# A change to a kernel

A Trainium2 kernel in Tile. Each change is traced through the code before it is run; then its result is given, and at the end why.

## The inputs

From the reference program:

~~~python
D_MODEL = 1024
BATCH = 1
SEQ = 512
DEPTH = 2
D_MIX = D_MODEL
HEAD_DIM = 64
DIFF_HEADS = D_MIX // 256
DIFF_QK_DIM = HEAD_DIM
DIFF_V_DIM = 2 * HEAD_DIM
DSA_HEADS = D_MIX // 256
DSA_DIM = HEAD_DIM
IDX_HEADS = D_MIX // 128
IDX_DIM = HEAD_DIM
FOX_HEADS = D_MIX // 256
FOX_DIM = HEAD_DIM
DIFF_WIDTH = DIFF_HEADS * DIFF_V_DIM
DSA_WIDTH = DSA_HEADS * DSA_DIM
FOX_WIDTH = FOX_HEADS * FOX_DIM
DSA_TOPK_MAX = 256
Q_BLOCK = 128
ROPE_THETA = 10000.0
LN_EPS = 1e-5
SUBLN_EPS = 1e-5
NEG_INF = -1e30
DEEPNORM_ALPHA = (2 * DEPTH) ** 0.25
DEEPNORM_BETA = (8 * DEPTH) ** -0.25
IDX_WEIGHT_SCALE = (IDX_HEADS * IDX_DIM) ** -0.5
VALUE_COLS = ('diff_v', 'dsa_v', 'fox_v')
IN_WIDTH = sum(n for _, n in IN_SPLITS)
GRID_W = 64
CTX_LEN = 256
N_MIXERS = 3
N_HEADS = 16
N_KV_HEADS = 4
HEAD_DIM_2 = D_MODEL // N_HEADS
Q_PER_KV = N_HEADS // N_KV_HEADS
QKV_DIM = (N_HEADS + 2 * N_KV_HEADS) * HEAD_DIM_2
ATTN_SCALE = HEAD_DIM_2 ** -0.5
BLOCK_Q = 128
WINDOW = 128
def setup_inputs(seed=0):
    out = dict(first_inputs(seed))
    for name, value in second_inputs(seed + 1).items():
        if name != "x":
            out[name + "_2"] = value
    return out
def setup_inputs(seed=0):
    import zlib
    import numpy as np
    out = dict(_drawn_inputs(seed))
    spreads = {}
    factors = {'b_f': 36.799,
     'lam_q1': 3.129,
     'lam_k1': 3.135,
     'lam_q2': 3.63,
     'g_subln': 8.0,
     'g_attn_2': 6.941,
     'sink_a_2': 8.0,
     'gq_b_2': 8.0,
     'gk_b_2': 8.0,
     'b_group_2': 4.978,
     'b_router_2': 7.699}
    for name, (base, spread) in spreads.items():
        noise = np.random.default_rng([zlib.crc32(name.encode()), seed]).standard_normal(out[name].shape)
        drawn = base * np.exp(spread * noise) if base else spread * noise
        out[name] = __import__('jax').numpy.asarray(drawn.astype(out[name].dtype))
    for name, factor in factors.items():
        out[name] = (out[name] * factor).astype(out[name].dtype)
    return out
~~~

## The kernel

This version passes the check below. Parts that the changes do not touch are left out, as marked.

~~~python
import math
from contextlib import ExitStack, nullcontext
import numpy as np
import concourse.bass as bass
import concourse.tile as tile
from concourse import mybir
from concourse.bass import ds
from concourse.masks import make_identity
F32 = mybir.dt.float32
F32R = mybir.dt.float32r
BF = mybir.dt.bfloat16
I32 = mybir.dt.int32
AF = mybir.ActivationFunctionType
ALU = mybir.AluOpType
AX = mybir.AxisListType
ET = mybir.EngineType
PSUM = bass.MemoryType.PSUM
DRAM = bass.MemoryType.DRAM
P = 128
S = 512
CT = 256
D = 1024
NT = S // P
NE = 32
FH = 512
NL = 2
# ... lines 27 to 30 left out
ALPHA = float((2 * NL) ** 0.25)
CAP = 96
SPC = NE * CAP // P
NPG = 11
NW = 4
LOOK = 4
BACK = 400
BG1 = 2
BG2 = 2
BIG = 1.0e6
C_DQ, C_DK, C_DV, C_SQ, C_SK, C_SV, C_IQ, C_IK, C_IW, C_FQ, C_FK, C_FV, C_FF, C_GT = (
    0, 512, 1024, 1536, 1792, 1856, 1920, 2432, 2496, 2504, 2760, 3016, 3272, 3276)
def host_tables():
    f32 = np.float32
    t = np.arange(S)
# ... lines 46 to 63 left out
class WStream:
# ... lines 65 to 67 left out
        self.tiles = []
# ... lines 69 to 72 left out
    def ahead(self, n):
        while len(self.tiles) < min(len(self.specs), self.used + n) and len(self.tiles) != self.stop:
            self.tiles.append(self.k.load_granule(*self.specs[len(self.tiles)][1:]))
# ... lines 76 to 81 left out
        self.tiles[self.used] = None
        self.used += 1
        return t
    def stop_after(self, key):
        self.stop = max(i for i, x in enumerate(self.specs) if x[0] == key) + 1
class Kernel:
    def __init__(self, nc, tc, ctx, a):
        self.nc, self.tc, self.a = nc, tc, a
        pool = lambda n, **k: ctx.enter_context(tc.tile_pool(name=n, bufs=1, **k))
        self.cp = pool("cp")
        self.wk = pool("wk")
        self.pg = pool("pgs")
        self.ps = ExitStack()
        ctx.enter_context(self.ps)
# ... lines 96 to 101 stand in the diff
        self.consts()
    def w4(self, name="w4", dt=F32, shape=(P, 1024)):
        return self.wk.tile(list(shape), dt, name=name, tag="w4", bufs=4)
    def w2(self, name="w2", dt=F32, shape=(P, 512)):
        return self.wk.tile(list(shape), dt, name=name, tag="w2", bufs=6)
    def pt(self, which, name, dt=F32):
        return self.wk.tile([P, 1536], dt, name=name, tag=which, bufs=2)
    def raw(self):
        return self.wk.tile([P, 4, 256], F32, name="raw", tag="raw", bufs=3)
    def sm(self, n, name="sm", dt=F32):
        if n <= 16:
            return self.wk.tile([P, n], dt, name=name, tag="sm", bufs=32)
        return self.wk.tile([P, n], dt, name=name, tag="sml", bufs=12)
    def page(self, shape, dt=F32, name="pg"):
        assert int(np.prod(shape)) <= 2048
        return self.pg.tile([P] + list(shape), dt, name=name, tag="pg", bufs=NPG)
    def wpage(self, shape, dt, name):
        return self.pg.tile([P] + list(shape), dt, name=name, tag="W", bufs=NW)
# ... lines 120 to 123 left out
    def mm(self):
        if not self.alone or not self.wide:
            return self.pp.tile([P, 512], F32, name="mm", tag="mm", bufs=1 if self.wide else 2)
        if self.other is None:
            t = self.sc()
            self.other = t[:, 512:]
            return t[:, :512]
        t, self.other = self.other, None
        return t
    def sc(self):
        return self.pp.tile([P, 1024], F32, name="sc", tag="sc", bufs=2)
    def sc2(self, n):
        if not self.wide:
            return [self.pp.tile([P, 512], F32, name="sc", tag="sc", bufs=3)[:, :n] for _ in range(2)]
        t = self.sc()
        return [t[:, 512 * m:512 * m + n] for m in range(2)]
    def set_alone(self, on):
        self.alone, self.other = on, None
    def av(self):
        return self.pp.tile([P, 512], F32, name="av", tag="av", bufs=1)
    def ta(self):
        return self.pp.tile([P, 512], F32, name="ta", tag="ta", bufs=2)
    def consts(self):
        nc, cp, a = self.nc, self.cp, self.a
        self.ident = cp.tile([P, P], F32, name="ident")
# ... lines 149 to 156 left out
        nc.gpsimd.affine_select(self.trib, self.onesb, pattern=[[1, P]], base=-1, channel_multiplier=-1,
                                compare_op=ALU.is_ge, fill=0.0)
        self.trif = cp.tile([P, P], F32, name="trif")
        nc.gpsimd.affine_select(self.trif, self.onesf, pattern=[[1, P]], base=0, channel_multiplier=-1,
                                compare_op=ALU.is_ge, fill=0.0)
# ... lines 162 to 164 left out
        nc.gpsimd.affine_select(self.maskf, z, pattern=[[-1, P]], base=0, channel_multiplier=1,
                                compare_op=ALU.is_ge, fill=NEG)
# ... lines 167 to 169 left out
        nc.gpsimd.affine_select(ml, z, pattern=[[1, P]], base=0, channel_multiplier=-1,
                                compare_op=ALU.is_ge, fill=NEG)
        self.maskl = cp.tile([P, P], BF, name="maskl")
        nc.vector.tensor_copy(self.maskl, ml)
        self.io = cp.tile([P, P], F32, name="io")
        nc.gpsimd.iota(self.io, pattern=[[1, P]], base=0, channel_multiplier=0, allow_small_or_imprecise_dtypes=True)
# ... lines 176 to 181 left out
        nc.gpsimd.iota(rid, pattern=[[0, 1]], base=0, channel_multiplier=1, allow_small_or_imprecise_dtypes=True)
# ... lines 183 to 194 left out
        self.nc.gpsimd.tensor_tensor(out, in_, self.nhalf.to_broadcast([P, n]), op=ALU.pow)
    def touch(self, t, late):
        self.nc.gpsimd.tensor_copy(t[0:1, 0:1], late[0:1, 0:1])
    def after(self, box):
        return self.tc.issue_after(box["last"].ins) if box else nullcontext()
# ... lines 200 to 203 left out
    def bg(self, n):
        pri = self.tc.cur_priority
        self.tc.cur_priority = pri + BACK
        while n > 0 and self.back:
            try:
                next(self.back[0])
                n -= 1
            except StopIteration:
                self.back.pop(0)
        self.tc.cur_priority = pri
# ... lines 214 to 219 stand in the diff
        hi = g[:, 0, :, :n]
        nc.scalar.copy(hi, rw[:, :, :n])
        (nc.vector if eng else nc.gpsimd).tensor_tensor(g[:, 1, :, :n], rw[:, :, :n], hi.bitcast(F32), op=ALU.subtract)
        return g
    def plan_w(self, key, w, cols, both=False):
        for kh in range(2):
            parts, o = [], 0
            for c0, wd in cols:
                parts.append((w[kh * 512:(kh + 1) * 512, c0:c0 + wd].rearrange("(k p) c -> p k c", p=P), 0, P, o, wd))
                o += wd
            self.ws.plan(key, parts, o, both and kh)
    def gran_mm(self, ps, xh, xl, sl, g, kh, c0, n, first, last):
# ... lines 232 to 237 left out
    def chunk_units(self, key, xh, xl, ntl, n, consume, gate=None, fine=False):
        gs = [self.ws.take(key) for _ in range(2)]
        for u in range(ntl // 2):
# ... lines 241 to 248 left out
            late = consume(u, ps)
# ... lines 250 to 253 left out
        for _ in self.chunk_units(*args):
            self.bg(4)
    def col_units(self, key, xh, xl, ntok, consume, gate=None):
        nc = self.nc
        gs = [self.ws.take(key) for _ in range(2)]
        for h in range(2):
# ... lines 260 to 267 left out
            late = consume(h, ps)
# ... lines 269 to 272 left out
        for _ in self.col_units(*args):
            self.bg(4)
    def pipeline(self, units, fill=None, bg=2, ada=0):
# ... lines 276 to 293 left out
    def split_evac(self, hi, lo, ps, scale=None):
# ... lines 295 to 301 left out
    def alloc_T(self, n, name):
        if n == CT:
            return [self.page([8, n], F32R, name=name) for _ in range(2)]
        return [Pair(*(self.page([4, n], F32R, name=name) for _ in range(2))) for _ in range(2)]
# ... lines 306 to 315 left out
    def stack(self, srcs, u, hi, lo, scale=None):
# ... lines 317 to 325 left out
    def rope(self, ps, u, nh, out, dup=False):
# ... lines 327 to 352 left out
        nm = self.sm(2, "nm")
# ... lines 354 to 372 left out
        ps = self.mm()
# ... lines 374 to 379 left out
        W = self.a["w_in"][l]
# ... lines 381 to 390 left out
        for nme, base in (("dq", C_DQ), ("dk", C_DK), ("dv", C_DV), ("gt", C_GT)):
# ... lines 392 to 425 left out
        def rope_units(key, dst, p0, scl, gate=None):
# ... lines 427 to 432 left out
        def gate_units(cs, gm, gate=None):
# ... lines 434 to 526 left out
        st = {"done": -1}
# ... lines 528 to 552 left out
        xT = None if last else self.alloc_T(S, "xT")
# ... lines 554 to 585 left out
                        end["last"] = nc.tensor.matmul(av[64 * m:64 * m + 64, j, :], value_of(j, m, kb),
                                                       w["pt"][:, m, kb, :], start=(kb == 0), stop=(kb == i),
                                                       tile_position=(0, 64 * m))
# ... lines 589 to 612 left out
        ps = self.out_mm(wos, mT[0], mT[1], t)
        r = rr[t // 2][:, t % 2, hf * 512:(hf + 1) * 512]
        self.nc.vector.scalar_tensor_tensor(r, r, ALPHA, ps, op0=ALU.mult, op1=ALU.add)
    def layer_norm(self, t, r, gb, xT):
        nc = self.nc
        st = self.sm(12, "st").rearrange("p (a b) -> p a b", b=6)
# ... lines 619 to 658 left out
                    nc.tensor.matmul(av[:, h, :], w["pt"][:, kb, :], vp[:, kb, h * P:(h + 1) * P],
                                     start=(kb == 0), stop=(kb == i))
# ... lines 661 to 695 left out
        ps = self.ta()
# ... lines 697 to 703 left out
        hi = self.w2("ch", F32R)
        lo = self.w2("cl", F32R)
# ... lines 706 to 715 left out
    def ada_prep(self):
        nc, a = self.nc, self.a
        cs = self.sm(16, "cs").rearrange("p (k r) -> p k r", r=2)
# ... lines 719 to 726 left out
    def ada_steps(self):
        nc, a = self.nc, self.a
        order = [(l, g, hh) for l in range(NL) for g in range(12) for hh in range(2)]
        tiles = {}
        def load(n):
            if n >= len(order) or n >= self.ada_end:
                return
            l, g, hh = order[n]
            w = a["w_ada_2"][l].rearrange("(p k) c -> p k c", k=8)
            c0 = g * 512 + hh * 256
            tiles[n] = []
            for kh in range(2):
                t = self.w4("ada", F32, (P, 4, 256))
                nc.sync.dma_start(t, w[:, 4 * kh:4 * kh + 4, c0:c0 + 256])
                tiles[n].append(t)
        def finish(l, g, s, b):
            cs = slice(g * 512, g * 512 + 512)
            ps = self.mm()[0:2, :]
            nc.tensor.matmul(ps, self.fr[:, 0:2], s, start=True, stop=True)
            nc.vector.tensor_tensor(b, ps, b, op=ALU.add)
            nc.gpsimd.dma_start(self.mods[l][0:2, cs], b)
        fin = None
        for n, (l, g, hh) in enumerate(order):
# ... lines 750 to 758 left out
            ps = self.mm()[:, :256]
# ... lines 760 to 763 left out
            nc.scalar.copy(s[:, hh * 256:hh * 256 + 256], ps)
            if fin:
                fin()
                fin = None
            if hh == 1:
                fin = lambda l=l, g=g, s=s, b=b: finish(l, g, s, b)
            yield
# ... lines 771 to 777 stand in the diff
        else:
            pgx = self.page([2, D], F32, name="mod")
            m = [pgx[:, x, :] for x in range(2)]
        for x in range(2):
            if late is not None:
                self.touch(m[x], late)
            self.mod_row(m[x], l, r, i + 1 - x)
        gt = self.pt("pt", "gain")[:, :D]
# ... lines 786 to 792 stand in the diff
        ss = self.sm(1, "ss")
        nc.scalar.activation(junk, x, AF.Square, accum_out=ss)
        ve = self.sm(1, "ve")
        nc.vector.tensor_scalar(ve, ss, 1.0 / D, 1e-6, op0=ALU.mult, op1=ALU.add)
# ... lines 797 to 808 stand in the diff
            for c in range(4):
                for kh in range(2):
                    parts = []
                    for e in range(2):
                        r0 = kh * 512 + e * 256
                        parts.append((Wo[r0:r0 + 256, 256 * c:256 * c + 256].rearrange("(k p) c -> p k c", p=64),
                                      64 * e, 64 * e + 64, 0, 256))
                    self.ws.plan(key, parts, 256, kh)
# ... lines 817 to 819 left out
        def q(r, cs):
# ... lines 821 to 858 left out
        nc.vector.tensor_reduce(ss, sq, axis=AX.X, op=ALU.add)
# ... lines 860 to 865 left out
    def kv_units(self, l, r, xT, ntl, kc, vv, fine=False):
        nc = self.nc
        ctx = r == 1
        off = 512 if ctx else 0
        def use_k(u, ps):
            kt = self.w2("kt").rearrange("p (t d) -> p t d", t=2)
            src = ps
            if l == 1:
                kn = kt if ctx else self.w2("kn").rearrange("p (t d) -> p t d", t=2)
                self.qk_norm(ps, 4, self.gk, kn)
                src = kn
            if not ctx:
                for tt in range(2):
                    self.rope2(src[:, tt, :], 2 * u + tt, 4, kt[:, tt, :].rearrange("p (h d) -> p h d", d=64))
            elif l == 0:
                nc.scalar.copy(kt, ps)
            return lambda: self.stack([kt[:, :, 0:128], kt[:, :, 128:256]], u, kc[0][:, :, off:], kc[1][:, :, off:], None)
        def use_v(u, ps):
            o = 4 if ctx else 0
            nc.scalar.copy(vv[:, o + 2 * u:o + 2 * u + 2, :], ps)
        yield from self.chunk_units((l, "k", r), xT[0], xT[1], ntl, 256, use_k, None, fine)
        yield from self.chunk_units((l, "v", r), xT[0], xT[1], ntl, 256, use_v, None, fine)
    def q_units(self, l, cs, xT, raw, fine=False):
        nc = self.nc
        for c in cs:
            rw = raw(c)
            def use(u, ps, rw=rw):
                src = ps
                if l == 1:
                    src = self.w2("qn").rearrange("p (t d) -> p t d", t=2)
                    self.qk_norm(ps, 4, self.gq, src)
                for tt in range(2):
                    nc.scalar.copy(rw[:, 2 * u + tt], src[:, tt, :].rearrange("p (e h d) -> p h e d", e=2, d=64))
            yield from self.chunk_units((l, "q", 0, c), xT[0], xT[1], NT, 256, use, None, fine)
# ... lines 900 to 931 left out
    def attend(self, c, j, i, qp, lat, kc, vv, box, avs, ns, end, done):
        nc = self.nc
        G = c // 2
# ... lines 935 to 991 left out
                    end["last"] = nc.tensor.matmul(box["av"][64 * e:64 * e + 64, x, :], vv[:, kb, g * 64:(g + 1) * 64],
                                                   w["pt"][:, e * nb + b, :], start=(b == 0), stop=(b == nb - 1),
                                                   tile_position=(0, 64 * e))
# ... lines 995 to 998 left out
        ps = self.out_mm(wos, mT[0], mT[1], t)
# ... lines 1000 to 1003 left out
        for _ in range(n):
# ... lines 1005 to 1007 left out
    def block2_attn(self, l, raw, first, kc, vv, more):
        nc, a = self.nc, self.a
        halves = [[None, None], [None, None]]
# ... lines 1011 to 1015 left out
        def store(c, j, n, sl):
            G, k = c // 2, 2 * (c % 2) + j
            def f(av):
# ... lines 1019 to 1022 left out
                hi, lo = halves[0][G], halves[1][G]
# ... lines 1024 to 1042 left out
        rr, wos, st = [None] * 2, [], {"done": -1}
# ... lines 1044 to 1052 left out
        def out(t):
            if t == 0:
                wos.extend(self.ws.take((l, "wo", 0)) for _ in range(4))
                st["gt"] = self.w4("gta")
                self.mod_row(st["gt"], l, 0, 2)
            if t % 2 == 0:
                rr[t // 2] = self.page([2, D], F32, name="rr")
                self.touch(rr[t // 2][:, 0, :], prep[3, 1][0][0][:, 0, :].bitcast(F32))
                nc.sync.dma_start(rr[t // 2], self.xs[t * P:(t + 2) * P, :].rearrange("(t p) d -> p t d", p=P))
            self.out2(t, 0, mT, wos, st["gt"], rr[t // 2][:, t % 2, 0:512])
        def fill():
            subs = [(c, j) for c in range(4) for j in range(2)]
# ... lines 1065 to 1070 stand in the diff
                    make(*subs[nxt])
                    nxt += 1
                if x >= 24 and t < NT and st["done"] >= t:
                    out(t)
# ... lines 1075 to 1080 left out
        wos2 = [self.ws.take((l, "wo", 0)) for _ in range(4)]
# ... lines 1082 to 1108 left out
    def ctx_out(self, l, mT):
        nc, a = self.nc, self.a
        xt = [self.w4("xc") for _ in range(2)]
# ... lines 1112 to 1114 left out
        for hf in range(2):
            gt = self.w2("gtc")
# ... lines 1117 to 1140 left out
        self.eid = self.cp.tile([P, 6, 2], F32, name="eid", tag="eid")
        self.pie = self.cp.tile([P, 6, 2], F32, name="pie", tag="pie")
        self.base = self.cp.tile([P, NE], F32, name="base", tag="base")
        nc.gpsimd.iota(self.base, pattern=[[CAP, NE]], base=0, channel_multiplier=0, allow_small_or_imprecise_dtypes=True)
        self.ixs = self.cp.tile([P, 2 * SPC], F32, name="ixs", tag="ixs")
# ... lines 1146 to 1149 left out
        ts = nc.vector.tensor_scalar
        si = self.sm(2, "si", I32)
        sp = self.sm(4, "sp", I32)
# ... lines 1153 to 1170 left out
    def ffn_in(self, l, r, t, xt, xstore):
        nc, a = self.nc, self.a
        tt, ts, stt = nc.vector.tensor_tensor, nc.vector.tensor_scalar, nc.vector.scalar_tensor_tensor
# ... lines 1174 to 1179 left out
        else:
            pgx = self.page([2, D], F32, name="hf")
            h, hT = pgx[:, 0, :], pgx[:, 1, :]
# ... lines 1183 to 1185 left out
        if hT is None:
            hT = self.pt("pt", "hfT")[:, :D]
        hT = hT.rearrange("p (k c) -> p k c", c=P)
# ... lines 1189 to 1194 left out
        ps = self.ta()[:, :40]
# ... lines 1196 to 1198 left out
        tt(lg, ps, self.br, op=ALU.add)
# ... lines 1200 to 1213 left out
        ef = self.eid[:, t, :]
# ... lines 1215 to 1222 left out
        tt(Ob, O[0], O[1], op=ALU.add)
        stt(dn, e2, 1.0, gs, op0=ALU.add, op1=ALU.mult)
# ... lines 1225 to 1228 left out
        nc.tensor.matmul(pf[:, 0:NE], self.trib, Ob, start=True, stop=True)
        nc.tensor.matmul(pf[:, NE:], self.onesb, Ob, start=True, stop=True)
        pos, jk, slot, big = self.sm(32, "pos"), self.sm(32, "jk"), self.sm(2, "slot"), self.sm(2, "big")
        tt(pos, self.base, pf[:, 0:NE], op=ALU.add)
        tt(self.base, self.base, pf[:, NE:], op=ALU.add)
        for j in range(2):
            stt(jk, O[j], 1.0, pos, op0=ALU.mult, op1=ALU.mult, accum_out=slot[:, j:j + 1])
        pie = self.pie[:, t, :]
        stt(pie, ef, -float(CAP), slot, op0=ALU.mult, op1=ALU.add)
        ts(big, pie, float(CAP), BIG, op0=ALU.is_ge, op1=ALU.mult)
        tt(slot, slot, big, op=ALU.add)
        yield
# ... lines 1241 to 1253 stand in the diff
        T = nt * P
        NOV = min(31, 2 * T // P + (2 * T) // (4 * CAP) + 1)
        wg, wu, wd = a["w_gate_2"][l], a["w_up_2"][l], a["w_down_2"][l]
        order = iter([(nm, e, w, h) for e in range(NE) for nm, w in (("g", wg), ("u", wu), ("d", wd)) for h in range(2)])
        pgs, seq = {}, [0]
        tt, ts, stt = nc.vector.tensor_tensor, nc.vector.tensor_scalar, nc.vector.scalar_tensor_tensor
        red = nc.vector.tensor_reduce
        B = lambda ap, sh: ap.to_broadcast([P] + list(sh))
        def load(n):
            for _ in range(n):
                nx = next(order, None)
                if nx is None:
                    return
                nm, e, w, h = nx
                if seq[0] % (NPG + NW) < NPG:
                    t = self.page([2048], F32, name="we")
                else:
                    t = self.wpage([2048], F32, "we")
                if seq[0] < NPG + NW:
                    self.touch(t, late[0 if seq[0] < NPG else 1])
                seq[0] += 1
                nc.sync.dma_start(t, w[e].rearrange("(p k) f -> p (k f)", p=P)[:, h * 2048:(h + 1) * 2048])
                pgs[nm, e, h] = t
        def gather(x, col):
# ... lines 1278 to 1285 stand in the diff
            hT = self.pt("p", "hT")[:, :D].rearrange("p (k c) -> p k c", c=P)
            for hb in range(2):
                tr = self.ta().rearrange("p (k c) -> p k c", c=P)
                for j in range(4):
                    nc.tensor.transpose(tr[:, j, :], xt[:, hb * 4 + j::8], self.ident)
                nc.vector.tensor_copy(hT[:, hb * 4:hb * 4 + 4, :], tr)
            return hT
        def project(nm, ps, hT, units, ks):
            for k in ks:
                for (c0, w, e) in units:
                    wt = pgs[nm, e, k // 4].rearrange("p (k f) -> p k f", k=4)
                    nc.tensor.matmul(ps[c0:c0 + w, :], hT[:, k, c0:c0 + w], wt[:, k % 4, :], start=(k == 0),
                                     stop=(k == 7), tile_position=pos_(w, c0))
        def gated(gu):
            s = self.w2("s")
            nc.scalar.activation(s, gu[0], AF.Silu)
            tt(s, s, gu[1], op=ALU.mult)
            return s
        def turn_s(s):
            tr = self.ta().rearrange("p (k c) -> p k c", c=P)
            for j in range(4):
                nc.tensor.transpose(tr[:, j, :], s[:, j::4], self.ident)
# ... lines 1308 to 1314 stand in the diff
                for j in range(4):
                    for (c0, w, e) in units:
# ... lines 1317 to 1329 stand in the diff
        xts = [self.w4(f"xg{i}") for i in range(2)]
        for x_ in xts:
# ... lines 1332 to 1338 stand in the diff
        cmx = self.sm(1, "cmx")
        cmi = self.cp.tile([P, 1], I32, name="cmi", tag="cmi")
        tt(cnt, self.base, eb, op=ALU.subtract)
        red(cmx, cnt, axis=AX.X, op=ALU.max)
        nc.vector.tensor_copy(cmi, cmx)
        load(NPG + NW)
        units = [[(c0, 32, (q * P + c0) // CAP) for c0 in range(0, P, 32)] for q in range(SPC)]
        for q in range(2):
            gather(xts[q], ixx[:, q:q + 1])
        hT = turn(xts[0])
        gu = self.sc2(512)
        at = 0
        for q in range(SPC):
            more = q + 1 < SPC
            project("g", gu[0], hT, units[q], range(at, 8))
            if more:
                hTn = turn(xts[(q + 1) % 2])
                if q + 2 < SPC:
                    gather(xts[q % 2], ixx[:, q + 2:q + 3])
            project("u", gu[1], hT, units[q], range(8))
            s = gated(gu)
            if more:
                gun = self.sc2(512)
            early = more and all(("g", u[2], 1) in pgs for u in units[q + 1])
            if early:
                project("g", gun[0], hTn, units[q + 1], range(0, 2))
            aT = turn_s(s)
# ... lines 1366 to 1452 stand in the diff
        self.xcs = self.dp.tile([CT, D], F32, name="xcs")
        self.hd = self.dp.tile([S + CT, D], F32, name="hd")
        self.yb = self.dp.tile([2 * (S + CT), D], F32, name="yb")
        self.mods = [self.dp.tile([2, 6 * D], F32, name=f"mods{l}") for l in range(NL)]
        self.tok = self.cp.tile([P, 6, 2], F32, name="tok")
        nc.gpsimd.iota(self.tok, pattern=[[2 * P, 6], [1, 2]], base=1, channel_multiplier=2,
                       allow_small_or_imprecise_dtypes=True)
# ... lines 1460 to 1463 left out
        xT = self.alloc_T(S, "xT")
# ... lines 1465 to 1470 left out
        for l in range(NL):
            self.ada_end = 24 * (l + 1)
            xT = self.block1_layer(l, xT, l == NL - 1)
            if upto == l + 1:
                return self.dump(self.xs)
        self.ada_end = 48
        for _ in self.adag:
# ... lines 1478 to 1480 left out
        self.gq = self.cp.tile([P, 64], F32, name="gq")
        self.gk = self.cp.tile([P, 64], F32, name="gk")
        nc.gpsimd.dma_start(self.gq, a["gq_b_2"][0].partition_broadcast(P))
        nc.gpsimd.dma_start(self.gk, a["gk_b_2"][0].partition_broadcast(P))
# ... lines 1485 to 1493 stand in the diff
            self.pend = f
        def emit(gen):
            for _ in gen:
                pass
        self.psum(True)
        kc, vv = kvt()
        self.moe_setup(0)
        m = self.mod_pair(0, 1, 0, a["g_attn_2"][0], True)
        cT = self.alloc_T(CT, "cT")
        for t in range(2):
            xt = self.pt("p", "xt")[:, :D]
# ... lines 1505 to 1512 left out
        xT = self.alloc_T(S, "xT")
        for t in range(NT):
            xt = self.pt("p", "xt")[:, :D]
# ... lines 1516 to 1518 left out
        pgs = []
        def raw(c):
            if c // 2 == len(pgs):
                pgs.append(self.page([2, NT, 2, 2, 64], F32, name="qraw"))
            return pgs[c // 2][:, c % 2]
        def begin(raw):
            rot = self.q_rope(raw(0))
            return self.q_prep(raw(0), rot, 0), rot
        def proj():
            yield from self.q_units(0, range(1), xT, raw, True)
            yield from self.kv_units(0, 0, xT, NT, kc, vv, True)
            yield from self.q_units(0, range(1, 4), xT, raw, True)
        self.pipeline(self.ctx_units(0, kc, vv, qm), proj())
        self.flush()
        self.ws.stop_after((0, "wo", 0))
        late = self.block2_attn(0, raw, begin(raw), kc, vv, self.ctx_out(0, qm))
        if upto == 3:
            return self.dump(self.xs)
# ... lines 1537 to 1549 stand in the diff
            return self.dump(self.xs)
        kc, vv = kvt()
        self.moe_setup(1)
        raws = {}
        def raw1(c):
# ... lines 1555 to 1566 stand in the diff
        def beg1(r, late):
            if not gf:
                gf[0] = self.w4("gfin")
                self.touch(gf[0], late)
                nc.sync.dma_start(gf[0], a["g_final_2"].partition_broadcast(P))
        def fin1(r, t, xt, xr):
            j = self.pt("pt", "junk")[:, :D]
            rs = self.rms(xt, j)
            nc.vector.scalar_tensor_tensor(xt, xt, rs, gf[0], op0=ALU.mult, op1=ALU.mult)
            nc.sync.dma_start(a["out"][0, t * P:(t + 1) * P, :], xt)
        self.moe(1, late, beg1, fin1)
# ... lines 1578 to 1604 left out
~~~

## The check

Each version is built for the chip and then run in the instruction-level simulator with its race detector on. The run must end, and the outputs must be finite and agree with the reference within bounds. A version can fail by a data race, a semaphore race, a deadlock, NaN or inf, wrong values, a read of memory that it has not written, or a refusal by the build. The simulator fills memory that was never written with NaN and refuses most reads of bytes that still belong to an earlier tile. Tile gives a tile its slot at its first write; tiles of one tag take their slots in the order in which the code first writes them, while other ready work may be reordered; a deadlock over slots is found when the kernel is built.

## Change 1, to the kernel above

~~~diff
--- before.py
+++ after.py
@@ -96,6 +96,7 @@
         self.psum(False)
         self.dp = pool("dp", space=DRAM)
         self.back = []
+        self.hold = []
         self.pend = None
         self.alone, self.other = True, None
         self.ws = WStream(self)
@@ -214,6 +215,8 @@
     def load_granule(self, parts, n, eng):
         nc = self.nc
         rw = self.raw()
+        if self.hold:
+            self.touch(rw[:, 0, :], self.hold.pop())
         for src, p0, p1, o, wd in parts:
             nc.sync.dma_start(rw[p0:p1, :, o:o + wd], src)
         g = self.wpage([2, 4, 256], F32R, "W")
@@ -771,7 +774,7 @@
         fin()
     def mod_row(self, dst, l, r, i):
         self.nc.sync.dma_start(dst, self.mods[l][r:r + 1, i * D:(i + 1) * D].rearrange("o d -> (o d)").partition_broadcast(P))
-    def mod_pair(self, l, r, i, g, small=False, late=None):
+    def mod_pair(self, l, r, i, g, small=False, late=None, defer=False):
         nc = self.nc
         if small:
             m = [self.w4("mod") for _ in range(2)]
@@ -786,7 +789,10 @@
         if late is not None:
             self.touch(gt, late)
         nc.sync.dma_start(gt, g.partition_broadcast(P))
-        nc.vector.scalar_tensor_tensor(m[0], m[0], 1.0, gt, op0=ALU.add, op1=ALU.mult)
+        fold = lambda: nc.vector.scalar_tensor_tensor(m[0], m[0], 1.0, gt, op0=ALU.add, op1=ALU.mult)
+        if defer:
+            return m, fold
+        fold()
         return m
     def rms(self, x, junk):
         nc = self.nc
@@ -797,12 +803,12 @@
         r = self.sm(1, "rstd")
         self.rsqrt(r, ve, 1)
         return r
-    def norm_mod(self, dst, x, m):
+    def norm_mod(self, dst, x, m, pool=False):
         nc = self.nc
         r = self.rms(x, dst)
         for c in (slice(0, 512), slice(512, 1024)):
             nc.vector.scalar_tensor_tensor(dst[:, c], x[:, c], r, m[0][:, c], op0=ALU.mult, op1=ALU.mult)
-            nc.vector.tensor_tensor(dst[:, c], dst[:, c], m[1][:, c], op=ALU.add)
+            (nc.gpsimd if pool and c.start else nc.vector).tensor_tensor(dst[:, c], dst[:, c], m[1][:, c], op=ALU.add)
     def plan_block2(self, l):
         Wq, Wo = self.a["w_qkv_2"][l], self.a["w_o_2"][l]
         def wo(key):
@@ -1065,6 +1071,8 @@
             nxt, t = 1, 0
             for x in range(len(seq) + 8):
                 next(more, None)
+                if x == 2:
+                    self.clear(self.yb, NT + CT // P if l == 0 else NT)
                 if x in (4, 12, 20):
                     rot[(x + 4) // 8] = self.q_rope(raw((x + 4) // 8))
                 if nxt < 8 and ((x % 4 == 1 and x < 24) or x == 24):
@@ -1241,13 +1249,15 @@
         product = self.onehots(slot, t, SPC, self.tok, r == 0 and t < NT - 1)
         yield
         tt(self.ixs, self.ixs, product(), op=ALU.add)
-    def to_index(self, ixs, iy, ixx, n):
+    def to_index(self, ixs, iy, ixx, isc, n):
         nc = self.nc
         emp = self.sm(32, "emp")[:, :n]
         nc.vector.tensor_scalar(emp, ixs, 0.0, BIG, op0=ALU.is_equal, op1=ALU.mult)
         nc.vector.scalar_tensor_tensor(emp, ixs, -1.0, emp, op0=ALU.add, op1=ALU.add)
         nc.vector.tensor_copy(iy, emp)
         nc.vector.tensor_scalar(ixx, iy, 1, None, op0=ALU.arith_shift_right)
+        for x, op in enumerate((ALU.is_lt, ALU.is_ge)):
+            nc.vector.tensor_scalar(isc[:, x, :n], emp, 2.0 * S, None, op0=op)
     def moe(self, l, late, begin, finish):
         nc, a = self.nc, self.a
         nt = NT if l == NL - 1 else NT + CT // P
@@ -1278,8 +1288,8 @@
             nc.gpsimd.indirect_dma_start(out=x, out_offset=None, in_=self.hd[:T, :],
                                          in_offset=bass.IndirectOffsetOnAxis(ap=col, axis=0),
                                          bounds_check=T - 1, oob_is_err=False)
-        def scatter(y, col):
-            nc.gpsimd.indirect_dma_start(out=self.yb[:2 * T, :], out_offset=bass.IndirectOffsetOnAxis(ap=col, axis=0),
+        def scatter(y, col, dst):
+            nc.gpsimd.indirect_dma_start(out=dst[:2 * T, :], out_offset=bass.IndirectOffsetOnAxis(ap=col, axis=0),
                                          in_=y, in_offset=None, bounds_check=2 * T - 1, oob_is_err=False)
         pos_ = lambda w, c0: (0, c0) if w < P else None
         def turn(xt):
@@ -1308,7 +1318,20 @@
             aT = self.w2("aT").rearrange("p (k c) -> p k c", c=P)
             nc.vector.tensor_copy(aT, tr)
             return aT
-        def down(aT, units, wcol):
+        def gate(isc):
+            halves = (slice(0, 512), slice(512, 1024))
+            if nt == NT:
+                return [gts[0][:, c] for c in halves]
+            g = [self.w2("gate") for _ in halves]
+            for x, c in zip(g, halves):
+                ts(x, gts[0][:, c], isc[:, 0:1], None, op0=ALU.mult)
+                stt(x, gts[1][:, c], isc[:, 1:2], x, op0=ALU.mult, op1=ALU.add)
+            return g
+        def evac(yt, Y, nh, wcol, g):
+            ys = slice(nh * 512, (nh + 1) * 512)
+            stt(yt[:, ys], Y, wcol, g[nh], op0=ALU.mult, op1=ALU.mult)
+            return yt[:, ys], ys
+        def down(aT, units, wcol, g, hi=None):
             yt = self.pt("pt", "yt")[:, :D]
             self.set_alone(False)
             for nh, Y in enumerate((self.mm(), self.av())):
@@ -1317,13 +1340,83 @@
                         wt = pgs["d", e, j // 2].rearrange("p (k f) -> p k f", k=2)
                         nc.tensor.matmul(Y[c0:c0 + w, :], aT[:, j, c0:c0 + w], wt[:, j % 2, nh * 512:(nh + 1) * 512],
                                          start=(j == 0), stop=(j == 3), tile_position=pos_(w, c0))
-                ys = slice(nh * 512, (nh + 1) * 512)
-                if nt > NT:
-                    nc.scalar.activation(yt[:, ys], Y, AF.Copy, scale=wcol)
-                else:
-                    stt(yt[:, ys], Y, wcol, gts[0][:, ys], op0=ALU.mult, op1=ALU.mult)
+                y, ys = evac(yt, Y, nh, wcol, g)
+                if hi is not None:
+                    nc.scalar.copy(hi[:, ys], y)
+                    tt(y.bitcast(F32R), y, hi[:, ys].bitcast(F32), op=ALU.subtract)
             self.set_alone(True)
             return yt
+        def overflow():
+            NB = -(-(T - CAP) // P)
+            thr = self.w2("thr")[:, :NE * NB].rearrange("p (e b) -> p e b", b=NB)
+            nc.gpsimd.iota(thr, pattern=[[0, NE], [P, NB]], base=CAP, channel_multiplier=0,
+                           allow_small_or_imprecise_dtypes=True)
+            tt(thr, B(cnt[:, :, None], (NE, NB)), thr, op=ALU.is_gt)
+            nov, ov0 = self.sm(32, "nov"), self.sm(33, "ov0")
+            red(nov, thr, axis=AX.X, op=ALU.add)
+            nc.vector.memset(ov0[:, 0:1], 0.0)
+            for e in range(NE):
+                tt(ov0[:, e + 1:e + 2], ov0[:, e:e + 1], nov[:, e:e + 1], op=ALU.add)
+            ixo = self.cp.tile([P, 64], F32, name="ixo", tag="ixo")
+            nc.vector.memset(ixo, 0.0)
+            for t in range(nt):
+                o1, jk, slot, big = self.sm(32, "o1"), self.sm(32, "jk"), self.sm(2, "slot"), self.sm(2, "big")
+                for j in range(2):
+                    ts(o1, self.io[:, 0:NE], self.eid[:, t, j:j + 1], None, op0=ALU.is_equal)
+                    stt(jk, o1, float(P), ov0[:, 0:NE], op0=ALU.mult, op1=ALU.mult, accum_out=slot[:, j:j + 1])
+                stt(slot, slot, -float(CAP), self.pie[:, t, :], op0=ALU.add, op1=ALU.add)
+                ts(big, self.pie[:, t, :], float(CAP), BIG, op0=ALU.is_lt, op1=ALU.mult)
+                tt(slot, slot, big, op=ALU.max)
+                tt(ixo[:, :2 * NOV], ixo[:, :2 * NOV], self.onehots(slot, t, NOV, self.tok, True)(), op=ALU.add)
+            oy, ox = (self.cp.tile([P, 32], I32, name=n_, tag=n_) for n_ in ("oy", "ox"))
+            iso = self.cp.tile([P, 2, 32], F32, name="iso", tag="iso")
+            self.to_index(ixo[:, :NOV], oy[:, :NOV], ox[:, :NOV], iso, NOV)
+            ef = self.sm(32, "ef")
+            for o in range(0, NOV, 16):
+                n = min(16, NOV - o)
+                ct = self.w2("ct")[:, :n * NE].rearrange("p (o e) -> p o e", e=NE)
+                tt(ct, B(ov0[:, None, 1:], (n, NE)), B(self.io[:, o:o + n, None], (n, NE)), op=ALU.is_le)
+                red(ef[:, o:o + n], ct, axis=AX.X, op=ALU.add)
+            ts(ef[:, :NOV], ef[:, :NOV], float(NE - 1), None, op0=ALU.min)
+            et = self.cp.tile([P, 32], I32, name="et", tag="et")
+            nc.vector.tensor_copy(et[:, :NOV], ef[:, :NOV])
+            nc.vector.tensor_copy(et[:, 31:32], ov0[:, NE:NE + 1])
+            m2 = nc.values_load(et[0:1, 31:32], min_val=0, max_val=NOV)
+            with self.tc.For_i(0, m2, 1) as b:
+                e = nc.values_load(et[0:1, ds(b, 1)], engines=[ET.SP], min_val=0, max_val=NE - 1)
+                def piece(w, j):
+                    t = self.raw().rearrange("p a b -> p (a b)")
+                    nc.sync.dma_start(t, w[ds(e, 1)].rearrange("o (p k) f -> p (o k f)", p=P)[:, j * 1024:(j + 1) * 1024])
+                    return t
+                cx = self.sm(2, "cx", I32)
+                nc.vector.tensor_copy(cx[:, 0:1], ox[:, ds(b, 1)])
+                nc.vector.tensor_copy(cx[:, 1:2], oy[:, ds(b, 1)])
+                cw, cs = self.sm(1, "cw"), self.sm(2, "cs")
+                nc.vector.tensor_copy(cw, ixo[:, ds(b + NOV, 1)])
+                for x in range(2):
+                    nc.vector.tensor_copy(cs[:, x:x + 1], iso[:, x, ds(b, 1)])
+                xo = self.raw().rearrange("p a b -> p (a b)")
+                nc.vector.memset(xo, 0.0)
+                gather(xo, cx[:, 0:1])
+                hT, gu = turn(xo), self.sc2(512)
+                for ps, w in zip(gu, (wg, wu)):
+                    for j in range(4):
+                        t = piece(w, j)
+                        for k in range(2):
+                            nc.tensor.matmul(ps, hT[:, 2 * j + k, :], t[:, k * 512:(k + 1) * 512],
+                                             start=(j + k == 0), stop=(j + k == 4))
+                aT = turn_s(gated(gu))
+                self.set_alone(False)
+                Ys = (self.mm(), self.av())
+                for j in range(4):
+                    t = piece(wd, j)
+                    for nh in range(2):
+                        nc.tensor.matmul(Ys[nh], aT[:, j, :], t[:, nh * 512:(nh + 1) * 512], start=(j == 0), stop=(j == 3))
+                yt, g = self.pt("pt", "yt")[:, :D], gate(cs)
+                for nh in range(2):
+                    evac(yt, Ys[nh], nh, cw, g)
+                self.set_alone(True)
+                scatter(yt, cx[:, 1:2], self.yb)
         gts = {r: self.w4("gtf") for r in range(2 if nt > NT else 1)}
         for r in gts:
             self.mod_row(gts[r], l, r, 5)
@@ -1332,7 +1425,8 @@
             nc.gpsimd.memset(x_, 0.0)
         iy = self.cp.tile([P, 32], I32, name="iy", tag="iy")
         ixx = self.cp.tile([P, 32], I32, name="ixx", tag="ixx")
-        self.to_index(self.ixs[:, :SPC], iy[:, :SPC], ixx[:, :SPC], SPC)
+        isc = self.cp.tile([P, 2, 32], F32, name="isc", tag="isc")
+        self.to_index(self.ixs[:, :SPC], iy[:, :SPC], ixx[:, :SPC], isc, SPC)
         eb = self.sm(32, "eb")
         nc.gpsimd.iota(eb, pattern=[[CAP, NE]], base=0, channel_multiplier=0, allow_small_or_imprecise_dtypes=True)
         cnt = self.cp.tile([P, NE], F32, name="cnt", tag="cnt")
@@ -1366,87 +1460,54 @@
             if early:
                 project("g", gun[0], hTn, units[q + 1], range(2, 4))
             at = 4 if early else 0
-            yt = down(aT, units[q], self.ixs[:, SPC + q:SPC + q + 1])
-            load(6 * len({u[2] for u in units[q]} - ({units[q + 1][0][2]} if more else set())))
-            scatter(yt, iy[:, q:q + 1])
-            if more:
-                hT, gu = hTn, gun
-            if q == SPC - 3:
-                rows = {}
-                for t in range(0, nt, 2):
-                    xr = self.xs[t * P:(t + 2) * P, :] if t < NT else self.xcs
-                    rows[t // 2] = self.page([2, D], F32, name="xr")
-                    nc.sync.dma_start(rows[t // 2], xr.rearrange("(t p) d -> p t d", p=P))
-                    begin(t // NT, rows[t // 2][:, 0, :])
-        m = nc.values_load(cmi[0:1, 0:1], min_val=0, max_val=T)
-        with self.tc.If(m > CAP):
-            NB = -(-(T - CAP) // P)
-            thr = self.w2("thr")[:, :NE * NB].rearrange("p (e b) -> p e b", b=NB)
-            nc.gpsimd.iota(thr, pattern=[[0, NE], [P, NB]], base=CAP, channel_multiplier=0,
-                           allow_small_or_imprecise_dtypes=True)
-            tt(thr, B(cnt[:, :, None], (NE, NB)), thr, op=ALU.is_gt)
-            nov, ov0 = self.sm(32, "nov"), self.sm(33, "ov0")
-            red(nov, thr, axis=AX.X, op=ALU.add)
-            nc.vector.memset(ov0[:, 0:1], 0.0)
-            for e in range(NE):
-                tt(ov0[:, e + 1:e + 2], ov0[:, e:e + 1], nov[:, e:e + 1], op=ALU.add)
-            ixo = self.cp.tile([P, 64], F32, name="ixo", tag="ixo")
-            nc.vector.memset(ixo, 0.0)
-            for t in range(nt):
-                o1, jk, slot, big = self.sm(32, "o1"), self.sm(32, "jk"), self.sm(2, "slot"), self.sm(2, "big")
-                for j in range(2):
-                    ts(o1, self.io[:, 0:NE], self.eid[:, t, j:j + 1], None, op0=ALU.is_equal)
-                    stt(jk, o1, float(P), ov0[:, 0:NE], op0=ALU.mult, op1=ALU.mult, accum_out=slot[:, j:j + 1])
-                stt(slot, slot, -float(CAP), self.pie[:, t, :], op0=ALU.add, op1=ALU.add)
-                ts(big, self.pie[:, t, :], float(CAP), BIG, op0=ALU.is_lt, op1=ALU.mult)
-                tt(slot, slot, big, op=ALU.max)
-                tt(ixo[:, :2 * NOV], ixo[:, :2 * NOV], self.onehots(slot, t, NOV, self.tok, True)(), op=ALU.add)
-            oy, ox = (self.cp.tile([P, 32], I32, name=n_, tag=n_) for n_ in ("oy", "ox"))
-            self.to_index(ixo[:, :NOV], oy[:, :NOV], ox[:, :NOV], NOV)
-            ct = self.pt("p", "ct")[:, :NOV * NE].rearrange("p (o e) -> p o e", e=NE)
-            tt(ct, B(ov0[:, None, 1:], (NOV, NE)), B(self.io[:, :NOV, None], (NOV, NE)), op=ALU.is_le)
-            ef = self.sm(32, "ef")
-            red(ef[:, :NOV], ct, axis=AX.X, op=ALU.add)
-            ts(ef[:, :NOV], ef[:, :NOV], float(NE - 1), None, op0=ALU.min)
-            et = self.cp.tile([P, 32], I32, name="et", tag="et")
-            nc.vector.tensor_copy(et[:, :NOV], ef[:, :NOV])
-            nc.vector.tensor_copy(et[:, 31:32], ov0[:, NE:NE + 1])
-            m2 = nc.values_load(et[0:1, 31:32], min_val=0, max_val=NOV)
-            with self.tc.For_i(0, m2, 1) as b:
-                e = nc.values_load(et[0:1, ds(b, 1)], engines=[ET.SP], min_val=0, max_val=NE - 1)
-                for nm, w in (("g", wg), ("u", wu), ("d", wd)):
-                    for h in range(2):
-                        t = self.page([2048], F32, name="we")
-                        nc.sync.dma_start(t, w[ds(e, 1)].rearrange("o (p k) f -> p (o k f)", p=P)[:, h * 2048:(h + 1) * 2048])
-                        pgs[nm, -1, h] = t
-                cx = self.sm(2, "cx", I32)
-                nc.vector.tensor_copy(cx[:, 0:1], ox[:, ds(b, 1)])
-                nc.vector.tensor_copy(cx[:, 1:2], oy[:, ds(b, 1)])
-                cw = self.sm(1, "cw")
-                nc.vector.tensor_copy(cw, ixo[:, ds(b + NOV, 1)])
-                gather(xts[0], cx[:, 0:1])
-                one = [(0, P, -1)]
-                hT, gu = turn(xts[0]), self.sc2(512)
-                for x in range(2):
-                    project("gu"[x], gu[x], hT, one, range(8))
-                scatter(down(turn_s(gated(gu)), one, cw), cx[:, 1:2])
-        ys = []
-        for t in range(nt):
-            ys.append(self.page([2, 1024], F32, name="y"))
-            nc.sync.dma_start(ys[t], self.yb[2 * t * P:2 * (t + 1) * P, :].rearrange("(p c) d -> p c d", c=2))
+            g = gate(isc[:, :, q])
+            hi = None if more else xts[1].bitcast(F32R)
+            yt = down(aT, units[q], self.ixs[:, SPC + q:SPC + q + 1], g, hi)
+            if not more:
+                break
+            load(6 * len({u[2] for u in units[q]} - {units[q + 1][0][2]}))
+            scatter(yt, iy[:, q:q + 1], self.yb)
+            hT, gu = hTn, gun
+            if q == SPC - 2:
+                m = nc.values_load(cmi[0:1, 0:1], min_val=0, max_val=T)
+                with self.tc.If(m > CAP):
+                    overflow()
+                rows, ys = {}, []
+                for r in range(2 if nt > NT else 1):
+                    ts_ = range(NT) if r == 0 else range(NT, nt)
+                    for t in ts_[::2]:
+                        xr = self.xs[t * P:(t + 2) * P, :] if t < NT else self.xcs
+                        rows[t // 2] = self.page([2, D], F32, name="xr")
+                        nc.sync.dma_start(rows[t // 2], xr.rearrange("(t p) d -> p t d", p=P))
+                    begin(r, rows[ts_[0] // 2][:, 0, :])
+                    for t in ts_:
+                        ys.append(self.page([2, D], F32, name="y"))
+                        nc.sync.dma_start(ys[t], self.yb[2 * t * P:2 * (t + 1) * P, :].rearrange("(p c) d -> p c d", c=2))
+                tf = self.sm(16, "tf")
+                nc.vector.tensor_copy(tf[:, 0:1], ixx[:, SPC - 1:SPC])
+                oh = self.pt("p", "oh", F32R)[:, :nt * P].rearrange("p (t c) -> p t c", c=P)
+                for t in range(nt):
+                    ts(tf[:, 1 + t:2 + t], tf[:, 0:1], -float(t * P), None, op0=ALU.add)
+                    ts(oh[:, t, :], self.io, tf[:, 1 + t:2 + t], None, op0=ALU.is_equal)
         for t in range(nt):
             r = 0 if t < NT else 1
             xr = self.xs[t * P:(t + 1) * P, :] if r == 0 else self.xcs[(t - NT) * P:(t - NT + 1) * P, :]
-            y, xt = ys[t], rows[t // 2][:, t % 2, :]
-            if nt > NT:
-                nc.gpsimd.tensor_tensor(y[:, 0, :], y[:, 0, :], y[:, 1, :], op=ALU.add)
-                for c in (slice(0, 512), slice(512, 1024)):
-                    tt(y[:, 0, c], y[:, 0, c], gts[r][:, c], op=ALU.mult)
-                    tt(xt[:, c], xt[:, c], y[:, 0, c], op=ALU.add)
-            else:
+            ps, y = self.sc(), ys[t]
+            nc.gpsimd.tensor_tensor(y[:, 0, :], y[:, 0, :], y[:, 1, :], op=ALU.add)
+            for c in (slice(0, 512), slice(512, 1024)):
                 for x in range(2):
-                    tt(xt, xt, y[:, x, :], op=ALU.add)
-            finish(r, t if r == 0 else t - NT, xt, xr)
+                    nc.tensor.matmul(ps[:, c], oh[:, t, :], (hi, yt.bitcast(F32R))[x][:, c], start=(x == 0), stop=False)
+                nc.tensor.matmul(ps[:, c], self.ident, y[:, 0, c], start=False, stop=True)
+            row = rows[t // 2][:, t % 2, :]
+            self.mark = {"last": tt(row, row, ps, op=ALU.add)}
+            finish(r, t if r == 0 else t - NT, row, xr)
+        self.hold = [ys[3][:, 0, :]] * 7
+    def clear(self, dst, nt):
+        z = self.w2("zero")
+        self.nc.vector.memset(z, 0.0)
+        for t in range(nt):
+            self.nc.sync.dma_start(dst[2 * t * P:2 * (t + 1) * P, :].rearrange("(p r) (c d) -> p (r c) d", p=P, d=512),
+                                   z[:, None, :].to_broadcast([P, 4, 512]))
     def run(self, upto=99):
         nc, a = self.nc, self.a
         self.xs = self.dp.tile([S, D], F32, name="xs")
@@ -1485,9 +1546,9 @@
         nc.gpsimd.dma_start(self.sink, a["sink_a_2"][0].partition_broadcast(P))
         nc.vector.tensor_scalar(self.nsink, self.sink, -1.0, None, op0=ALU.mult)
         kvt = lambda: ([self.page([2, 768], F32R, name="kc") for _ in range(2)], self.page([6, 256], F32, name="vv"))
-        def normed(dst, t, xt, m):
+        def normed(dst, t, xt, m, pool=False):
             h = self.pt("pt", "h")[:, :D]
-            self.norm_mod(h, xt, m)
+            self.norm_mod(h, xt, m, pool)
             return lambda: self.transpose_split(h, dst, t)
         def defer(f):
             self.flush()
@@ -1537,13 +1598,15 @@
         st = {}
         def beg0(r, late):
             if r not in st:
-                st[r] = [self.mod_pair(1, r, 0, a["g_attn_2"][1], False, late), None]
+                st[r] = [*self.mod_pair(1, r, 0, a["g_attn_2"][1], False, late, True), None]
         def fin0(r, t, xt, xr):
-            if st[r][1] is None:
-                st[r][1] = self.alloc_T(S if r == 0 else CT, "xT")
+            if st[r][2] is None:
+                with self.after(self.mark):
+                    st[r][1]()
+                st[r][2] = self.alloc_T(S if r == 0 else CT, "xT")
             if r == 0:
                 nc.sync.dma_start(xr, xt)
-            defer(normed(st[r][1], t, xt, st[r][0]))
+            defer(normed(st[r][2], t, xt, st[r][0], True))
         self.moe(0, late, beg0, fin0)
         self.flush()
         if upto == 4:
@@ -1555,12 +1618,12 @@
             if c not in raws:
                 raws[c] = self.w4("qraw", F32, (P, NT, 2, 2, 64))
             return raws[c]
-        emit(self.q_units(1, range(1), st[0][1], raw1))
-        emit(self.kv_units(1, 0, st[0][1], NT, kc, vv))
+        emit(self.q_units(1, range(1), st[0][2], raw1))
+        emit(self.kv_units(1, 0, st[0][2], NT, kc, vv))
         first = begin(raw1)
-        emit(self.kv_units(1, 1, st[1][1], 2, kc, vv))
+        emit(self.kv_units(1, 1, st[1][2], 2, kc, vv))
         self.flush()
-        late = self.block2_attn(1, raw1, first, kc, vv, self.q_units(1, range(1, 4), st[0][1], raw1, True))
+        late = self.block2_attn(1, raw1, first, kc, vv, self.q_units(1, range(1, 4), st[0][2], raw1, True))
         if upto == 5:
             return self.dump(self.xs)
         gf = {}
~~~

### Trace

1. The diff by hunk, in order.
 - `self.hold`, and a `touch` of `rw` in `load_granule`: tag `raw`, three slots.
 - `mod_pair(..., defer)`: the multiply into `m[0]` becomes a closure `fold`; `gt` has tag `pt`.
 - `norm_mod(pool)`: the second half of one add goes to GpSimd.
 - `fill` calls `self.clear(self.yb, ...)` at x == 2: a `w2` tile, DMAs to DRAM.
 - `to_index` gains `isc`, [P, 2, 32] fp32.
 - `scatter` takes `dst`; `gate` (`w2`) and `evac` are new; `down` takes `g` and `hi`.
 - `overflow` becomes a function, streaming weights through `raw` in [P, 1024] pieces.
 - Main loop: the last chunk (q = 23) is no longer scattered. At q == 22 come the overflow `If`, the `rows`/`ys` pages, `begin`, and the one-hot `oh` (tag `p`).
 - Final loop: `ps = self.sc()`, one-hot matmuls, an identity matmul, an add, `self.mark`, `finish`; then `self.hold`.
 - `beg0`/`fin0` keep `[m, fold, None]` and run `fold` inside `self.after(self.mark)`; index 1 becomes 2 at the uses.

2. `clear`. `dst[2*t*P:2*(t+1)*P, :]` is [256, 1024]; `(p r) (c d) -> p (r c) d` with r = 2, c = 2, d = 512 gives [128, 4, 512], matching `z[:, None, :].to_broadcast([P, 4, 512])`. For l = 0, nt is 6, so all 1536 rows of `yb` are covered; for l = 1, nt is 4, covering 1024 rows. Rows whose slot lies in chunk 23 are therefore zero when `ys` reads them.

3. Is the one-hot replacement for the last scatter right? Chunk 23 is slots 2944..3071: experts 30 (32 slots) and 31 (96). `tf` holds the token `ixx`, and `oh[slot, t, c]` is 1 where `io[c] == tf - 128 t`. The product `oh.T @ hi` sums the slots of a token. An empty slot has `ixs` 0, so its index is near 999999 and its `ixx` near 499999, which matches no token. `hi` is the rounded copy and `yt` receives the remainder, so both parts are added. The values are right.

4. Does `hi = xts[1].bitcast(F32R)` overwrite data still needed? `turn(xts[(q + 1) % 2])` at q = 22 turns `xts[1]` for q = 23, and no gather follows (q + 2 = 24). The overflow gathers into `xo`, not `xts`. The tile is free to be reused.

5. `overflow` arithmetic. Piece j of `wg` holds k = 2j, 2j+1, matched by `hT[:, 2 * j + k, :]`. `start=(j + k == 0)` is true only at (0,0), and `stop=(j + k == 4)` only at (3,1). `wd` piece j is k = j of four, matched by `aT[:, j, :]`. `sc` has two slots; `gun` for q = 23 holds one, leaving one for the loop's `sc2`. `memset(xo, 0.0)` precedes the gather, so skipped rows are defined.

6. Pages at the tail. Weight tiles 180..191 belong to experts 30 and 31; 180 % 15 = 0, so 180..190 take all eleven `pg` slots and 191 takes a `W` slot. At q = 22 the code asks in order for rows0, rows1, mod0, ys0..ys3, rows2, mod1, ys4, ys5: eleven again. Are they reachable while q = 23 is still to run? Eight `g` and `u` pages of experts 30 and 31 become free when chunk 23's gate and up projections end, which need none of the new pages. The first eight new pages (up to rows2) can follow. The remaining three follow the down matmuls, which need `mm` and `av` in PSUM. Pages alone do not lock.

7. Tag `pt`: `pt(self, which, ...)` gives `tag=which, bufs=2`. The tiles of tag `pt` in code order from q = 22 to q = 23 in layer 0 are:
 - `yt` of q = 22, released after its scatter;
 - (inside the `If`) the overflow's `yt`;
 - `gain` from `begin(0, ...)`, written by `self.touch(gt, late)` and a DMA;
 - `gain` from `begin(1, ...)`, likewise;
 - `yt` of q = 23, first written by `evac` in `down`.
 Layer 0 has nt = 6, so `for r in range(2 if nt > NT else 1)` does call `begin` twice, with r = 0 and r = 1. `beg0` creates the pair each time because `r not in st`.

8. When do the `gain` tiles leave their slots? In the old code `mod_pair` ended with the multiply that reads `gt`, so each gain went away as soon as its own DMAs landed. Now `beg0` passes `True` for `defer`, and the only reader of `gt` is `fold`. It is called in `fin0`:
 `with self.after(self.mark):` / `st[r][1]()`.
 For r = 0 that is at t = 0 of the final loop, for r = 1 at t = 4. Until then both `pt` slots hold gains.

9. Could the scheduler hoist `fold` ahead of chunk 23? By its data it could, since it needs only `m[0]` and `gt`. But `self.after(self.mark)` opens `issue_after` on `self.mark["last"]`, which is `tt(row, row, ps, op=ALU.add)` on VectorE. `fold` is also on VectorE, so it gets an edge behind that add and cannot go first.

10. The add for t = 0 reads `ps`, whose matmuls take `(hi, yt.bitcast(F32R))[x]` as operands, with `yt` the q = 23 tile. So the chain is:
 - `yt`(23) needs a `pt` slot, both held by gain0 and gain1;
 - gain0 is released by fold 0;
 - fold 0 waits behind the add of t = 0;
 - that add waits for matmuls that read `yt`(23).
 The chain closes on itself. gain1 is no way out: fold 1 follows the add of t = 4, which needs the same `yt`.

11. Could `yt`(23) take a slot before gain1? First writes within a tag follow code order, and `begin(1, ...)` stands at q = 22, before `down` of q = 23. Gain1's first write needs rows2, the eighth page, reachable by step 6. Nothing between frees a third slot; `oh` uses tag `p`.

12. Remaining places. The GpSimd add in `norm_mod` works on SBUF tiles only. `self.hold` keeps `ys[3]` for seven granules; its page lifetime passes through left-out lines and is not settled here. Layer 1 never uses `defer`.

13. Weighing: the cycle in steps 7 to 11 depends on no data and no schedule, and lies in the unrolled layer-0 code after the `If`, so it is met while slots are assigned. No value or access fault was found ahead of it. The forecast is a deadlock over the two `pt` slots, found when the kernel is built.

Verdict before the run: it deadlocks (chance of passing: 4 in 100).

### Result

The version deadlocked.

~~~text
DeadlockException: Deadlock detected!
Tile ixs_18708 (needed by I-18709, InstMemset from kernel.py::1154) is waiting for a slot of tag 'ixs' (without tag= or offset=, a tile's tag is its name) of pool 'cp' (bufs=1); all of that tag's slots are held by ixs_8934.
Tile yt_18435 (needed by I-18454, InstTensorScalarPtr from kernel.py::1332) is waiting for a slot of tag 'pt' of pool 'wk' (bufs=2); all of that tag's slots are held by gain_18331, gain_18349.
Tile raw_19026 (needed by I-19027, InstDMACopy from kernel.py::221) is waiting for a slot of tag 'raw' (without tag= or offset=, a tile's tag is its name) of pool 'wk' (bufs=3); all of that tag's slots are held by raw_18737, raw_18864, raw_18870.
Tile W_18740 (needed by I-18741, InstTensorCopy from kernel.py::224) is waiting for a slot of tag 'W' (without tag= or offset=, a tile's tag is its name) of pool 'pgs' (bufs=4); all of that tag's slots are held by W_18715, W_18722, W_18728, W_18734.
If the tiles on a line above must be live at the same time, raise bufs= for their tag or give some of them another tag.
  line 1664, in kernel: with tile.TileContext(nc) as tc:
~~~

## Trying a fix

Steps 7 to 11 found it: yt_18435 is chunk 23's `yt`, and gain_18331 and gain_18349 are gain0 and gain1. Both gains hold the same `g_attn_2[1]`. One shared gain, folded twice behind the first marked add, leaves `yt` a slot and then frees one for `h`.

~~~diff
--- before.py
+++ after.py
@@ -775,5 +775,5 @@
     def mod_row(self, dst, l, r, i):
         self.nc.sync.dma_start(dst, self.mods[l][r:r + 1, i * D:(i + 1) * D].rearrange("o d -> (o d)").partition_broadcast(P))
-    def mod_pair(self, l, r, i, g, small=False, late=None, defer=False):
+    def mod_pair(self, l, r, i, g, small=False, late=None, defer=False, gt=None):
         nc = self.nc
         if small:
@@ -786,11 +786,12 @@
                 self.touch(m[x], late)
             self.mod_row(m[x], l, r, i + 1 - x)
-        gt = self.pt("pt", "gain")[:, :D]
-        if late is not None:
-            self.touch(gt, late)
-        nc.sync.dma_start(gt, g.partition_broadcast(P))
+        if gt is None:
+            gt = self.pt("pt", "gain")[:, :D]
+            if late is not None:
+                self.touch(gt, late)
+            nc.sync.dma_start(gt, g.partition_broadcast(P))
         fold = lambda: nc.vector.scalar_tensor_tensor(m[0], m[0], 1.0, gt, op0=ALU.add, op1=ALU.mult)
         if defer:
-            return m, fold
+            return m, fold, gt
         fold()
         return m
@@ -1596,12 +1597,15 @@
         if upto == 3:
             return self.dump(self.xs)
-        st = {}
+        st, gain = {}, [None]
         def beg0(r, late):
             if r not in st:
-                st[r] = [*self.mod_pair(1, r, 0, a["g_attn_2"][1], False, late, True), None]
+                m, fold, gain[0] = self.mod_pair(1, r, 0, a["g_attn_2"][1], False, late, True, gain[0])
+                st[r] = [m, fold, None]
         def fin0(r, t, xt, xr):
             if st[r][2] is None:
-                with self.after(self.mark):
-                    st[r][1]()
+                if r == 0:
+                    with self.after(self.mark):
+                        for s in st.values():
+                            s[1]()
                 st[r][2] = self.alloc_T(S if r == 0 else CT, "xT")
             if r == 0:
~~~

Tag `pt` then holds one gain and chunk 23's `yt`. The add of t = 0 can run, both folds follow it, and `h` takes the gain's slot while `yt` stays until t = 5. Fold 1 now needs the mod1 page at t = 0, which the down matmuls free without `yt`. The remaining risk is the page chain: `h` waits for four `xT` pages, and `ys[3]` waits for seven granule touches. These seem to close, so a pass is likelier than not. Chance of passing: 72 in 100.

The patched version was refused by the build.

~~~text
DOES NOT COMPILE: [INTERNAL_ERROR] [NCC_INLA001] Unhandled exception with message: === BIR verification failed ===
Reason: Instruction output is consumed by FP32r matmult I-18476 but is not rounded to FP32r
Instruction: I-18451
Opcode: TensorScalarPtr
Instruction Source: (TensorScalarPtr: I-18451)Source Kernel "kernel:"File "kernel.py",line 1333
Output index: 0
Argument AP:
Access Pattern: [[1536,128],[1,512]]
Offset: 0
Memory Location: {yt_18432}@SB<0,88992>(128x6144)#Internal DebugInfo: <yt_18432||[128, 1536]>
[cut]
~~~

### A second try, on top of the first

The deadlock that the first try aimed at no longer shows; another fault that it hid now does. The build refuses I-18451, the `stt` in `evac` at kernel.py line 1333, which writes `yt_18432` unrounded while FP32r matmul I-18476 reads that location; the rest is cut. Change 1's line `tt(y.bitcast(F32R), y, ...)` rounds the remainder in place, yet the verifier still counts the earlier write of the same bytes. The remainder therefore has to go to a tile that only rounded writes reach. `hi = None if more else xts[1].bitcast(F32R)` may be open to the same objection, though the quoted part of the message does not name it: `xts[1]` was written by a memset and by gathers in plain fp32. Fresh `w4` tiles of dtype F32R serve for both. Tag `pt` would be worse, since its slots must serve the gain and `h`.

~~~diff
--- before.py
+++ after.py
@@ -1333,5 +1333,5 @@
             stt(yt[:, ys], Y, wcol, g[nh], op0=ALU.mult, op1=ALU.mult)
             return yt[:, ys], ys
-        def down(aT, units, wcol, g, hi=None):
+        def down(aT, units, wcol, g, hi=None, lo=None):
             yt = self.pt("pt", "yt")[:, :D]
             self.set_alone(False)
@@ -1345,5 +1345,5 @@
                 if hi is not None:
                     nc.scalar.copy(hi[:, ys], y)
-                    tt(y.bitcast(F32R), y, hi[:, ys].bitcast(F32), op=ALU.subtract)
+                    tt(lo[:, ys], y, hi[:, ys].bitcast(F32), op=ALU.subtract)
             self.set_alone(True)
             return yt
@@ -1463,6 +1463,6 @@
             at = 4 if early else 0
             g = gate(isc[:, :, q])
-            hi = None if more else xts[1].bitcast(F32R)
-            yt = down(aT, units[q], self.ixs[:, SPC + q:SPC + q + 1], g, hi)
+            hi, lo = (None, None) if more else [self.w4(n_, F32R) for n_ in ("hi", "lo")]
+            yt = down(aT, units[q], self.ixs[:, SPC + q:SPC + q + 1], g, hi, lo)
             if not more:
                 break
@@ -1498,5 +1498,5 @@
             for c in (slice(0, 512), slice(512, 1024)):
                 for x in range(2):
-                    nc.tensor.matmul(ps[:, c], oh[:, t, :], (hi, yt.bitcast(F32R))[x][:, c], start=(x == 0), stop=False)
+                    nc.tensor.matmul(ps[:, c], oh[:, t, :], (hi, lo)[x][:, c], start=(x == 0), stop=False)
                 nc.tensor.matmul(ps[:, c], self.ident, y[:, 0, c], start=False, stop=True)
             row = rows[t // 2][:, t % 2, :]
~~~

Every write to `hi` and `lo` is now declared F32R, so the quoted rule is met. Tag `w4` has four slots: two `gtf` and two `xg` in layer 0, and one `gtf`, `gfin` and two `xg` in layer 1. Both `xg` tiles end with their last transposes, so the new pair fits. Chunk 23's `yt` leaves `pt` sooner. The build stopped before simulation, so a later fault in values, pages or reads may still be hidden, but a pass is likelier. Chance of passing: 76 in 100.

The patched version passed the check.

The pass confirms that one shared gain cures the deadlock. The new `lo` tile meets the build's rounding rule; in place, the rounded remainder already overwrote the unrounded write, so this move changes no value and only satisfies the verifier. Moving `hi` was not tested alone, so no message shows that the verifier would also have refused `xts[1]`. The patched version was not run on a chip. It gives up the reuse of `xts[1]` and the separate fold at t = 4, since both folds now follow the add of t = 0. Folding r = 1 at once in `beg0`, which would free gain1's slot without waiting for `yt`, was not tried.

## Why change 1 failed

The deciding rule is the slot count: a slot of tag `pt` comes back only after the last use of its tile, and `bufs=2` gives two. Before the change `mod_pair` folded at once, so no gain waited for chunk 23's `yt`.

A second fault stood behind it. The build's verifier refuses an FP32r matmul operand when an unrounded write to its location counts as an input, even if a rounded write of the same bytes follows in place. Before the change no matmul read `yt`, which was only scattered. A rounded copy and a rounded remainder in tiles of their own keep the rule.

On a chip. The build stops while the instructions are being ordered, so no program exists and nothing reaches a chip.

The trace in hindsight. Steps 7 to 11 decided the first failure, and they hold. No step asked whether the build accepts a remainder rounded in place as an FP32r operand: step 3 followed the values and step 4 the lifetime. Step 12 left `self.hold` open. The patched version keeps it and passes, so its page lifetime closes for the check, though no run tested that hunk alone.

To carry over. When a change defers the last read of a pooled tile, count the tiles of that tag first written before the deferred read. Check whether the instruction the read is ordered behind needs one of them. When a change feeds a tile to an FP32r matmul, check each write to that tile, including one that a later write replaces.
